# A change to a kernel

A Trainium2 kernel in Tile. Each change is traced through the code before it is run; then its result is given, and at the end why.

## The inputs

From the reference program:

~~~python
D_MODEL = 1024
BATCH = 1
SEQ = 2048
DEPTH = 1
DA_HEADS = 4
DA_HEAD_DIM = 64
DA_V_DIM = 2 * DA_HEAD_DIM
DA_WIDTH = DA_HEADS * DA_V_DIM
QK_WIDTH = DA_HEADS * 2 * DA_HEAD_DIM
FT_GROUPS = 4
FT_GROUP_DIM = 128
FT_WIDTH = FT_GROUPS * FT_GROUP_DIM
MIX_WIDTH = DA_WIDTH + FT_WIDTH
IN_PROJ_WIDTH = 2 * QK_WIDTH + DA_WIDTH + FT_WIDTH
D_FF = 2816
CONV_WIDTH = 3
Q_BLOCK = 128
EPS = 1e-6
SUBLN_EPS = 1e-5
kernel_name = "hybrid_diffattn_fnet_convffn_encoder"
_drawn_inputs = setup_inputs
def setup_inputs(seed: int = 0) -> dict:
    key = jax.random.key(seed)
    ks = jax.random.split(key, 16)
    f32 = jnp.float32
    nrm = lambda k, shape, s: (jax.random.normal(k, shape, f32) * s)
    return {
        "x": jax.random.normal(ks[0], (BATCH, SEQ, D_MODEL), f32),
        "g_mix": 1.0 + nrm(ks[1], (DEPTH, D_MODEL), 0.02),
        "w_in": nrm(ks[2], (DEPTH, D_MODEL, IN_PROJ_WIDTH), D_MODEL ** -0.5),
        "lambda_q1": nrm(ks[3], (DEPTH, DA_HEAD_DIM), 0.1),
        "lambda_k1": nrm(ks[4], (DEPTH, DA_HEAD_DIM), 0.1),
        "lambda_q2": nrm(ks[5], (DEPTH, DA_HEAD_DIM), 0.1),
        "lambda_k2": nrm(ks[6], (DEPTH, DA_HEAD_DIM), 0.1),
        "g_subln": 1.0 + nrm(ks[7], (DEPTH, DA_V_DIM), 0.02),
        "w_ft": nrm(ks[8], (DEPTH, FT_GROUPS, FT_GROUP_DIM, FT_GROUP_DIM), FT_GROUP_DIM ** -0.5),
        "w_out": nrm(ks[9], (DEPTH, MIX_WIDTH, D_MODEL), MIX_WIDTH ** -0.5),
        "g_ffn": 1.0 + nrm(ks[10], (DEPTH, D_MODEL), 0.02),
        "w_up": nrm(ks[11], (DEPTH, D_MODEL, 2 * D_FF), D_MODEL ** -0.5),
        "w_conv": nrm(ks[12], (DEPTH, CONV_WIDTH, 2 * D_FF), CONV_WIDTH ** -0.5),
        "b_conv": nrm(ks[13], (DEPTH, 2 * D_FF), 0.01),
        "w_down": nrm(ks[14], (DEPTH, D_FF, D_MODEL), D_FF ** -0.5),
        "g_final": 1.0 + nrm(ks[15], (D_MODEL,), 0.02),
    }
def setup_inputs(seed=0):
    import zlib
    import numpy as np
    out = dict(_drawn_inputs(seed))
    spreads = {}
    factors = {'lambda_q1': 4.03,
     'lambda_k1': 2.924,
     'lambda_q2': 8.0,
     'g_subln': 5.391,
     'g_ffn': 4.649,
     'b_conv': 8.0,
     'g_final': 2.864}
    for name, (base, spread) in spreads.items():
        noise = np.random.default_rng([zlib.crc32(name.encode()), seed]).standard_normal(out[name].shape)
        drawn = base * np.exp(spread * noise) if base else spread * noise
        out[name] = __import__('jax').numpy.asarray(drawn.astype(out[name].dtype))
    for name, factor in factors.items():
        out[name] = (out[name] * factor).astype(out[name].dtype)
    return out
~~~

## The kernel

This version passes the check below. Parts that the changes do not touch are left out, as marked.

~~~python
import functools
import math
from contextlib import ExitStack
import numpy as np
import concourse.bass as bass
import concourse.tile as tile
from concourse import mybir
from concourse.masks import make_identity
F32 = mybir.dt.float32
F32R = mybir.dt.float32r
F16 = mybir.dt.float16
BF16 = mybir.dt.bfloat16
AF = mybir.ActivationFunctionType
ALU = mybir.AluOpType
PSUM = bass.MemoryType.PSUM
DRAM = bass.MemoryType.DRAM
P = 128
D = 1024
S = 2048
NB = S // P
KB = D // P
# ... lines 22 to 24 left out
DFF = 2816
NF = DFF // P
HALF = 512
# ... lines 28 to 32 left out
DIST = 2 * S - P
PINNED = 2
class Block:
    def __init__(self, ctx, tc, a):
        self.ctx, self.tc, self.nc, self.a = ctx, tc, tc.nc, a
        nc = self.nc
        self.const = ctx.enter_context(tc.tile_pool(name="const", bufs=1))
        self.dram = ctx.enter_context(tc.tile_pool(name="scratch", bufs=1, space=DRAM))
        self.ident = self.const.tile([P, P], F32, name="ident")
        make_identity(nc, self.ident)
        self.mhalf = self.const.tile([P, 2], F32, name="mhalf")
        nc.gpsimd.memset(self.mhalf, -0.5)
        self.ones = self.const.tile([P, 1], F32, name="ones")
        nc.gpsimd.memset(self.ones, 1.0)
        self.fs = self.const.tile([P, H, NB], F32, name="fs")
        self.neglam = self.const.tile([P, 1], F32, name="neglam")
        self.g08 = self.const.tile([P, 1], F32, name="g08")
        dt = lambda name, shape, t=F32R: self.dram.tile(shape, t, name=name)
        self.qd = dt("qd", [H, 2, 2, DH, S])
        self.kd = dt("kd", [H, 2, 2, DH, S])
        self.vd = dt("vd", [NB, P, H, 2, P])
        self.rsd = dt("rsd", [S], F32)
# ... lines 55 to 61 stand in the diff
        kw = {} if space is None else {"space": space}
        if side is not None:
            kw["side"] = side
        return es.enter_context(self.tc.tile_pool(name=name, bufs=bufs, reuse_waits="tile", **kw))
    def split(self, src, hi, lo, scale=None, lo_engine=None, hi_engine=None):
        nc = self.nc
        if scale is None:
            r = nc.scalar.activation(hi, src, AF.Copy)
            return r, (lo_engine or nc.vector).tensor_tensor(lo, src, hi.bitcast(F32), ALU.subtract)
        if hi_engine is None:
            r = nc.scalar.activation(hi, src, AF.Copy, scale=scale)
        else:
            r = hi_engine.tensor_scalar(hi, src, scale, 0.0, ALU.mult, ALU.add)
        return r, nc.vector.scalar_tensor_tensor(lo, src, scale, hi.bitcast(F32), ALU.mult, ALU.subtract)
    def rstd(self, pool, xt, name, jk=None, out=None, behind=None):
        nc = self.nc
        t = pool.tile([P, 3], F32, tag="rs", bufs=3, name=f"{name}_rs")
        if jk is None:
            jk = pool.tile([P, D], BF16, tag="junk", bufs=1, name=f"{name}_j")
        r = nc.scalar.activation(jk, xt, AF.Square, accum_out=t[:, 0:1])
        if behind is not None:
            self.issue_after(r, behind)
        nc.gpsimd.tensor_scalar(t[:, 1:2], t[:, 0:1], 1.0 / D, EPS, ALU.mult, ALU.add)
        out = t[:, 2:3] if out is None else out
        nc.gpsimd.tensor_tensor(out, t[:, 1:2], self.mhalf[:, 0:1], ALU.pow)
        return out
    def transpose_split(self, psum, src, dst, name, behind=None):
        nc = self.nc
        for half in range(2):
            pt = psum.tile([P, HALF], F32, tag="tp", name=f"{name}_{half}")
            for j in range(4):
                c = (half * 4 + j) * P
                r = nc.tensor.transpose(pt[:, j * P:(j + 1) * P], src[:, c:c + P], self.ident)
                if behind is not None:
                    self.issue_after(r, behind)
            v = pt.rearrange("p (j t) -> p j t", j=4)
            for hi, lo, c0, c1 in dst(half * 4, half * 4 + 4):
                last = self.split(v[:, :, c0:c1], hi, lo)
        return last
    def mm3(self, ps, terms, first=True, last=True, again=False):
        mm = functools.partial(self.nc.tensor.matmul, ps, skip_group_check=again)
        n = len(terms)
        for i, (ah, al, bh, bl) in enumerate(terms):
            mm(ah, bh, start=first and i == 0, stop=False)
            mm(ah, bl, start=False, stop=False)
            r = mm(al, bh, start=False, stop=last and i == n - 1)
        return r
    def issue_after(self, r, prev, wait=False):
        kind = mybir.DependencyClass.Sync if wait else mybir.DependencyClass.NoSync
        self.tc.add_manual_dep(
            r.ins, prev.ins.name, mybir.DependencyInfo(kind, mybir.DependencyReason.DATA), reason="order")
        return r
    def in_proj(self, es_u, es_f):
        nc, a = self.nc, self.a
        up = self.pool(es_u, "u", 1, side="right")
        self.up = up
        with ExitStack() as es, ExitStack() as es01:
# ... lines 119 to 130 left out
            def weights(c0, first=False):
                out = []
                for kb in range(KB):
                    if not first:
                        st = w.tile([P, W], F32, tag="wst", bufs=4, name=f"wst{c0}_{kb}")
                        nc.sync.dma_start(st, a["w_in"][kb * P:(kb + 1) * P, c0:c0 + W])
                    else:
                        if kb % 2 == 0:
                            st2 = up.tile([P, 2, W], F32, tag="u", bufs=18, name=f"wst{c0}_{kb}")
# ... lines 140 to 143 left out
                    self.last_hi, self.last_lo = self.split(
                        st, wt[:, 0, :], wt[:, 1, :], gm[:, kb:kb + 1],
                        hi_engine=nc.gpsimd if first and kb % 2 else None)
                    out.append(wt)
                return out
            def natural(wt, tb, name, first=False):
                g, c = tb // 4, slice(tb % 4 * P, tb % 4 * P + P)
                ps = pso.tile([P, HALF], F32, tag="o", name=name)
                if first:
                    for n, (ht, part) in enumerate(((hth, 0), (htl, 0), (hth, 1)) if tb == 0 else ((hth, 0), (hth, 1), (htl, 0))):
                        for kb in range(KB):
                            r = nc.tensor.matmul(ps[:, :W], ht[g][:, kb, c], wt[kb][:, part, :],
                                                 start=n + kb == 0, stop=n == 2 and kb == KB - 1)
                            self.issue_after(r, self.last_busy)
                    return ps[:, :W]
                self.mm3(ps[:, :W], [(hth[g][:, kb, c], htl[g][:, kb, c], wt[kb][:, 0, :], wt[kb][:, 1, :])
                                     for kb in range(KB)])
                return ps[:, :W]
            rs = w.tile([P, NB], F32, name="rs")
            with ExitStack() as esn:
# ... lines 164 to 169 left out
                def stats(tb, behind=None):
                    xt = p.tile([P, D], F32, tag="xt", bufs=3, name=f"xn{tb}")
                    nc.sync.dma_start(xt, a["x"][tb * P:(tb + 1) * P, :])
                    return self.rstd(p, xt, f"n{tb}", xt, out=rs[:, tb:tb + 1], behind=behind)
                busy = pst.tile([P, HALF], F32, tag="tp", name="busy")
# ... lines 175 to 179 left out
                u = [up.tile([P, HALF], F32, tag="u", bufs=18, name=f"u{n}") for n in range(NB)]
                r = {}
                for tb in range(NB):
                    if tb < NB - 1:
# ... lines 184 to 186 left out
                    if tb == NB - 4:
# ... lines 188 to 190 left out
                    if tb >= NB - 3:
                        r[tb - NB + 3] = stats(tb - NB + 3)
                wt = wt2
                for tb in range(NB):
                    if tb + 3 < NB:
# ... lines 196 to 200 left out
            pt = pst.tile([P, HALF], F32, tag="tp", name="rs_t")
            nc.tensor.transpose(pt[:NB, :P], rs, self.ident)
            rt = p.tile([P, HALF], F32, tag="z", bufs=1, name="rt")[:NB, :P]
            nc.vector.tensor_copy(rt, pt[:NB, :P])
            nc.sync.dma_start(self.rsd.rearrange("(n p) -> n p", p=P), rt)
            for b in range(2):
                wt = weights(1024 + b * W)
                for tb in range(NB):
                    ps = natural(wt, tb, f"pv{b}_{tb}")
                    st = p.tile([P, 2, 2, P], F32R, tag="zst", name=f"vst{b}_{tb}")
                    self.split(ps.rearrange("p (h d) -> p h d", h=2), st[:, :, 0, :], st[:, :, 1, :], rs[:, tb:tb + 1])
# ... lines 212 to 216 left out
            for blk, b, gs in ((1, 0, range(4)), (1, 1, range(4)), (0, 0, (0, 1)), (0, 1, (0, 1)),
                               (0, 1, (2,)), (0, 0, (2, 3)), (0, 1, (3,))):
                dst = self.kd if blk else self.qd
                if (blk, b, gs) == (0, 1, (2,)):
                    es01.close()
                    self.fourier_operands(es_f, pst)
                else:
                    wt = weights(blk * HALF + b * W)
                for g in gs:
                    row = p.tile([P, HALF], F32, tag="row", name=f"row{blk}{b}{g}")
                    nc.sync.dma_start(row, self.rsd[g * HALF:(g + 1) * HALF].partition_broadcast(P))
                    for hh in range(2):
                        h, cs = 2 * b + hh, slice(hh * P, hh * P + P)
                        ps = pso.tile([P, HALF], F32, tag="o", name=f"pz{blk}_{h}_{g}")
                        self.mm3(ps, [(wt[kb][:, 0, cs], wt[kb][:, 1, cs], hth[g][:, kb, :], htl[g][:, kb, :])
                                      for kb in range(KB)])
                        st = p.tile([P, 2, HALF], F32R, tag="zst", name=f"zst{blk}_{h}_{g}")
                        z = p.tile([P, HALF], F32, tag="z", bufs=1, name=f"z{blk}_{h}_{g}")
                        nc.vector.scalar_tensor_tensor(
                            z, ps, 1.0 if blk else -1.0 / (math.sqrt(DH) * SLOPES[h]),
                            row, ALU.mult, ALU.mult)
                        self.split(z, st[:, 0, :], st[:, 1, :])
                        for c in range(2):
                            (nc.scalar if blk or gs[-1] < 3 else nc.sync).dma_start(
                                dst[h, c, :, :, g * HALF:(g + 1) * HALF].rearrange("l d t -> d l t").bitcast(F32),
                                st[c * DH:(c + 1) * DH].bitcast(F32))
    def fft16(self, u):
# ... lines 244 to 247 left out
        def new():
            count[0] += 1
            return self.up.tile([P, HALF], F32, tag="u", bufs=18, name=f"ft{count[0]}")
# ... lines 251 to 255 left out
        def stt(x, s, y, op=ALU.add):
# ... lines 257 to 259 left out
        def pair(x, y):
            return tt(x, y, ALU.add), tt(x, y, ALU.subtract)
# ... lines 262 to 272 left out
        f0, im[4] = pair(C[3], C[1])
        yield
        re[0], re[8] = pair(e0, f0)
# ... lines 276 to 303 left out
    def fourier_operands(self, es, pst):
        nc, a = self.nc, self.a
        tp = self.tp = self.pool(es, "ft_t", 1)
        self.cp = self.pool(es, "ft_c", 1)
        self.comp = {}
        self.channel_matrices(tp, pst)
        self.tbl = {}
        for k in range(9):
            c0 = P if k % 8 == 0 else 0
            st = tp.tile([P, 3 * P], F32, tag="si", bufs=2, name=f"tst{k}")
            nc.sync.dma_start(st[:, c0:], a["dft"][k, :, c0:])
            t = tp.tile([P, 2, 3 * P - c0], F32R, name=f"tbl{k}")
# ... lines 316 to 319 left out
    def components(self, pool, gg, k):
        for nm, src in (("r", self.re[k]), ("i", self.im[k])):
            if src is not None:
                t = pool.tile([P, 2, W], F32R, tag=f"c{k}{nm}", name=f"cmp{gg}{k}{nm}")
                self.split(src[:, gg * W:(gg + 1) * W], t[:, 0, :], t[:, 1, :],
                           lo_engine=self.nc.gpsimd if k % 2 else self.nc.vector)
                self.comp[k, nm] = t
    def fourier(self, es, es_u, attention_loads, attention):
        nc, a = self.nc, self.a
        with ExitStack() as esp:
# ... lines 330 to 337 left out
            def positions(g, j):
                cg = slice(g % 2 * P, g % 2 * P + P)
                f = ft[g, j] = fp.tile([P, 2, 3, 2, P], F32R, tag="f", bufs=3, name=f"f{g}_{j}")
                for k in range(3 * j, 3 * j + 3):
# ... lines 342 to 346 left out
                    for nm in ("r", "i"):
                        if (k, nm) in comp:
                            t, b = comp[k, nm], tbl[k, nm]
                            terms.append((t[:, 0, cg], t[:, 1, cg], b[:, 0], b[:, 1]))
                    self.mm3(pb, terms)
                    self.split(pb.rearrange("p (r s) -> p r s", r=2), f[:, 0, k - 3 * j], f[:, 1, k - 3 * j])
            def channels(g, j):
# ... lines 354 to 358 left out
                for r, ps in ((0, pr), (1, pi)):
                    self.mm3(ps[:, :3 * P], [(mx[:, g, 0, r], mx[:, g, 1, r], f[:, 0, :, r, :], f[:, 1, :, r, :])])
                si = self.tp.tile([P, 3 * P], F32, tag="si", bufs=2, name=f"si{g}_{j}")
# ... lines 362 to 395 left out
    KV_AT = {5: ("k", 1), 16: ("v", 1), 20: ("k", 2), 24: ("v", 2), 36: ("k", 3), 41: ("v", 3)}
# ... lines 397 to 421 left out
                pm = pst.tile([P, HALF], F32, tag="tp", name=f"pm{g}")
# ... lines 423 to 425 left out
    def lambdas(self, p, behind):
# ... lines 427 to 439 left out
        nc.vector.tensor_scalar(self.neglam, self.neglam, -LAMBDA_INIT, None, ALU.add)
    def load_q(self, h, n, behind=None):
        qt = self.kp.tile([P, 4, HALF], F32R, tag="q", name=f"q{h}_{n}")
        for r in range(2):
# ... lines 444 to 446 left out
            if behind is not None:
                self.issue_after(load, behind, True)
        return qt
    def out_weights(self, sp, slot, kb, part=0, tag="wost"):
        nc, a = self.nc, self.a
        st = sp.tile([P, D], F32, tag=tag, name=f"wost{kb}")
# ... lines 453 to 455 left out
        for half in range(2):
# ... lines 457 to 460 left out
    def attention_loads(self, es_k):
        kp = self.kp = self.pool(es_k, "at_k", 2, side="right")
        self.k0, self.q0 = self.load_k(0), self.load_q(0, 0)
        self.dist = kp.tile([P, 2 * S], F16, tag="dist", bufs=1, name="dist")
        self.nc.gpsimd.dma_start(self.dist[:, :DIST], self.a["dist"])
    def attention(self, pss):
        nc, a = self.nc, self.a
        with ExitStack() as es:
            sp = self.pool(es, "at_s", 4, side="right")
            zp = self.pool(es, "at_z", 3, side="right")
            neglam, g08, dist = self.neglam, self.g08, self.dist
            units = [(h, i) for h in range(H) for i in range(NB)]
            NU = len(units)
            ks, vs, qs = {0: self.k0}, {}, {(0, 0): self.q0}
            zs, sums, recips, ats, pos = {}, {}, {}, {}, {}
            def scores(n, c, half):
                h, i = units[n]
                if c == 0 and half == 0:
# ... lines 479 to 483 left out
                    kind, head = self.KV_AT.get(n, (None, None))
                    if kind == "k":
                        ks[head] = self.load_k(head)
                    if kind == "v":
                        vs[head] = self.load_v(head)
                    sums[n] = (sp.tile([P, 4], F32, tag="mn", name=f"mn{n}"), sp.tile([P, 2], F32, tag="ss", name=f"ss{n}"))
                    if n % 2 == 0:
                        recips[n // 2] = sp.tile([P, 2, 2], F32, tag="rr", name=f"rr{n}")
                mn, ss = sums[n]
                if half == 0:
                    zs[n, c] = zp.tile([P, S], F32, tag=f"z{c}", name=f"z{n}_{c}")
                zt, qt, kt = zs[n, c], qs[h, i // 4], ks[h]
                ps = pss.tile([P, 1024], F32, tag="s", name=f"s{n}_{c}{half}")
                for l in range(2):
                    for j in range(2):
                        k0 = half * 1024 + j * HALF
                        nc.tensor.matmul(ps[:, j * HALF:(j + 1) * HALF], qt[:, 2 * c + l, i % 4 * P:i % 4 * P + P],
                                         kt[:, c, k0:k0 + HALF], start=l == 0, stop=l == 1)
                d0 = (NB - 1 - i) * P + half * 1024
                m0 = c * 2 + half
                nc.vector.tensor_tensor_reduce(
                    zt[:, half * 1024:(half + 1) * 1024], ps, dist[:, d0:d0 + 1024], SLOPES[h],
                    3.0e38 if half == 0 else mn[:, m0 - 1:m0], ALU.add, ALU.min, mn[:, m0:m0 + 1])
# ... lines 507 to 509 left out
            def combine(n, half):
                z, z1, ss, rr = zs[n, 0], zs[n, 1], sums[n][1], recips[n // 2][:, n % 2, :]
                x = slice(half * 1024, (half + 1) * 1024)
                if half == 0:
                    nc.vector.reciprocal(rr, ss)
                    cfs[n] = sp.tile([P, 1], F32, tag="cf", name=f"cf{n}")
                    nc.vector.tensor_scalar(cfs[n], ss[:, 0:1], neglam[:, 0:1], rr[:, 1:2], ALU.mult, ALU.mult)
                    self.scale_half(0, z1[:, x], cfs[n])
                else:
                    self.scale_half(1, z1[:, x], cfs.pop(n))
                nc.gpsimd.tensor_tensor(z[:, x], z[:, x], z1[:, x], ALU.add)
            def transposes(n, g):
                if n % 2 == 0:
                    ats[n // 2, g] = tp.tile([P, 4, 2, W], F32R, tag="at", name=f"at{n}_{g}")
# ... lines 524 to 530 left out
            def values(pr, kbs):
# ... lines 532 to 535 left out
                self.mm3(pos[pr][:, :W], [(vt[:, kb, 0, :], vt[:, kb, 1, :], ats[pr, kb // 4][:, kb % 4, 0, :],
                                           ats[pr, kb // 4][:, kb % 4, 1, :]) for kb in kbs],
                         first=kbs[0] == 0, last=kbs[-1] == NB - 1)
            def finish(pr, stage):
                h, i = units[2 * pr]
                po, pm = pos[pr][:, :W], pos[pr][:, W:]
                if stage == 0:
# ... lines 543 to 547 left out
                else:
                    osq = outs.pop(pr)
# ... lines 550 to 552 left out
                    f = sp.tile([P, 2], F32, tag="f", name=f"f{pr}")
                    t = sp.tile([P, 2], F32, tag="ft", name=f"ft{pr}")
                    nc.gpsimd.tensor_tensor(f, r0, r0, ALU.mult)
                    nc.vector.tensor_tensor(t, pm[:, 0:2], f, ALU.mult)
                    nc.gpsimd.tensor_scalar(t, t, 1.0 / P, SUBLN_EPS, ALU.mult, ALU.add)
# ... lines 558 to 565 left out
            def shared(name):
                if name not in made:
                    made[name] = self.slot(name, [2, 2, D], f"wo_{name}")
                return made[name]
            def own(tag, bufs, kb):
                return self.kp.tile([P, 1, 2, D], F32R, tag=tag, bufs=bufs, name=f"wo{kb}")
# ... lines 572 to 574 left out
            for kb, load, split, slot, part in (
                    (4, 192, 196, x1, 0), (5, 196, 200, x1, 1), (6, 240, 244, q(6), 0), (7, 252, 256, q(7), 0),
                    (0, 254, 258, x0, 0), (1, 256, 260, x0, 1), (2, 258, 262, lambda: own("dist", 1, 2), 0)):
                for step in (load, split):
                    steps.setdefault(step, []).append((slot, kb, part))
            loading = {}
            LAG, outs, cfs = 2, {}, {}
            for t in range(4 * (NU + LAG + 4)):
                if t < 4 * LAG:
                    yield
                elif t == 4 * LAG:
                    yield
                    tp = self.pool(es, "at_t", 6)
# ... lines 588 to 595 left out
                for args in steps.get(t, ()):
# ... lines 597 to 600 left out
                for stage, lag in enumerate((8, 10)):
                    if v >= lag and (v - lag) % 8 == 0 and (v - lag) // 8 < NU // 2:
                        finish((v - lag) // 8, stage)
# ... lines 604 to 613 left out
    def scale_rows(self, p, pt, h, i, behind=None):
        nc = self.nc
        r = nc.tensor.transpose(pt[:4, :P], self.fs[:, h, i:i + 4], self.ident)
        if behind is not None:
            self.issue_after(r, behind)
        st = p.tile([4, P], F32, tag="fsr", bufs=1, name=f"fsr{h}_{i}")
        nc.vector.tensor_copy(st, pt[:4, :P])
        nc.sync.dma_start(self.fsd[i:i + 4, h], st)
    def norm(self, p, hn, x2, gain, name, jk):
        r = self.rstd(p, x2, name, jk)
        return self.nc.vector.scalar_tensor_tensor(hn, x2, r, gain, ALU.mult, ALU.mult)
    def out_proj(self, pieces):
        nc, a = self.nc, self.a
        with ExitStack() as es:
# ... lines 628 to 633 left out
            def fetch(tb):
# ... lines 635 to 637 left out
                nc.sync.dma_start(fr, self.fsd[tb].partition_broadcast(P))
                raw[tb] = mt, fr
            def load(tb):
                mt, fr = raw.pop(tb)
                ms = []
                nc.gpsimd.tensor_tensor(mt[:, :H], mt[:, :H], fr, ALU.mult)
                for half in (1, 0):
                    m2 = p.tile([P, 4, 2, P], F32R, tag="ms", bufs=4, name=f"ms{tb}_{half}")
                    _, lo = self.split(mt[:, 4 * half:4 * half + 4], m2[:, :, 0, :], m2[:, :, 1, :],
                                       lo_engine=nc.gpsimd if half else None)
                    if half:
                        self.pool_last = lo
                    ms.insert(0, m2)
                x2 = p.tile([P, D], F32, tag="xh", bufs=4, name=f"x2_{tb}")
                nc.sync.dma_start(x2, a["x"][tb * P:(tb + 1) * P, :])
                ready[tb] = ms, x2
            def half(tb, half, between=None):
                ms, x2 = ready[tb]
# ... lines 656 to 658 left out
                ps = pso.tile([P, HALF], F32, tag="o", name=f"o{tb}_{half}")
                mm = self.mm3(ps, [term(kb) for kb in range(H, KB)], last=False)
                if between is not None:
                    between(mm)
                mm = self.mm3(ps, [term(kb) for kb in range(H)], first=False)
                nc.vector.tensor_tensor(x2[:, c], ps, x2[:, c], ALU.add)
                return mm
            def close(tb):
                ms, x2 = ready.pop(tb)
                hn = p.tile([P, D], F32, tag="xh", bufs=4, name=f"hn{tb}")
                if tb < NB - 1:
                    self.norm(p, hn, x2, gffn, f"h{tb}", hn)
                else:
                    t = p.tile([P, 3], F32, tag="rs", bufs=3, name="h_last")
                    cols = [slice(i * HALF, (i + 1) * HALF) for i in range(2)]
                    for i, c in enumerate(cols):
                        nc.scalar.activation(hn[:, c], x2[:, c], AF.Square, scale=1.0 / 32, accum_out=t[:, i:i + 1])
                    nc.gpsimd.tensor_scalar(t[:, 0:1], t[:, 0:1], EPS, 0.0, ALU.add, ALU.add)
                    nc.gpsimd.tensor_tensor(t[:, 1:2], t[:, 1:2], t[:, 0:1], ALU.add)
                    nc.gpsimd.tensor_tensor(t[:, 2:3], t[:, 1:2], self.mhalf[:, 0:1], ALU.pow)
                    for c in cols:
                        nc.vector.scalar_tensor_tensor(hn[:, c], x2[:, c], t[:, 2:3], gffn[:, c], ALU.mult, ALU.mult)
                nc.scalar.dma_start(self.x2d[tb], x2)
                def transposes(behind):
                    for half in range(2):
                        pt = pst.tile([P, HALF], F32, tag="tp", name=f"ht{tb}_{half}")
                        for j in range(4):
                            c = (half * 4 + j) * P
                            r = nc.tensor.transpose(pt[:, j * P:(j + 1) * P], hn[:, c:c + P], self.ident)
                            if behind is not None:
                                self.issue_after(r, behind)
                        hs = p.tile([P, HALF], F32, tag="hs", bufs=2, name=f"hs{tb}_{half}")
                        nc.scalar.activation(hs, pt, AF.Copy)
                        nc.scalar.dma_start(
                            self.htd[4 * half:4 * half + 4, :, tb * P:(tb + 1) * P].rearrange("k p t -> p k t"),
                            hs.rearrange("p (k t) -> p k t", k=4))
# ... lines 695 to 698 left out
            for _ in self.out_weights(w, lambda: w.tile([P, 1, 2, D], F32R, name="wo3"), H - 1, tag="g"):
                pass
            gffn = w.tile([P, D], F32, tag="g", name="gffn")
            nc.scalar.dma_start(gffn, a["g_ffn"].partition_broadcast(P))
            for tb in range(NB):
                if tb + 2 < NB:
# ... lines 705 to 707 left out
                if tb == 3:
                    self.scale_rows(p, pst.tile([P, HALF], F32, tag="tp", name="fsr"), H - 1, NB - 4, mm)
                if tb + 1 < NB:
# ... lines 711 to 718 left out
            close(NB - 1)(None)
    def sums(self, pool, blocks, name, eng, second=False, behind=None):
        nc = self.nc
        x11, x12, x21, x22 = blocks
        new = lambda n: pool.tile([P, HALF], F32, tag="sum", bufs=3, name=f"{name}_{n}")
        t1, t2, t4 = new("t1"), new("t2"), new("t4")
        tt = eng.tensor_tensor
        if not second:
            tt(t1, x21, x22, ALU.add)
            tt(t2, t1, x11, ALU.subtract)
            tt(x21, x11, x21, ALU.subtract)
            tt(t4, x12, t2, ALU.subtract)
            return t1, t2, x21, t4
        r = tt(t1, x21, x11, ALU.subtract)
        if behind is not None:
            self.issue_after(r, behind)
        tt(t2, x22, t1, ALU.subtract)
        tt(x21, x22, x21, ALU.subtract)
        tt(t4, x12, t2, ALU.subtract)
        return t1, t2, x21, t4
    def b_slot(self, i, grp):
        pool = self.big if i < 4 else self.mp
# ... lines 741 to 753 stand in the diff
        nc = self.nc
        st = {}
        def load(kb):
            if kb % 2 == 0:
                t = self.sp.tile([P, 4, HALF], F32, tag="st", bufs=1, name=f"hb0_{kb}")
                st[kb] = [t[:, i] for i in range(4)]
            else:
                t = [self.sp.tile([P, 2, HALF], F32, tag=f"a{i}", bufs=1, name=f"hb0_{kb}{i}") for i in range(2)]
                st[kb] = [t[i // 2][:, i % 2] for i in range(4)]
            for i in range(4):
                nc.sync.dma_start(st[kb][i], self.htd[kb + 4 * (i % 2), :, i // 2 * HALF:(i // 2 + 1) * HALF])
        load(0)
        load(1)
        yield
        for kb in range(4):
            x11, x21, x12, x22 = st[kb]
            t1, t2, t3, t4 = self.sums(self.sp, (x11, x21, x12, x22), f"hs0_{kb}", nc.gpsimd, True, self.pool_last)
            yield
            for n, (o, v) in enumerate(zip(out, (x11, t1, t2, x21))):
                if n == 2:
                    yield
                self.split(v, o[:, 0, kb], o[:, 1, kb])
            nc.gpsimd.dma_start(self.bd[0, :, kb], t3)
            nc.gpsimd.dma_start(self.bd[1, :, kb], t4)
            if kb + 2 < 4:
                load(kb + 2)
            yield
    def stage(self, name):
        self.n_stage += 1
        i = self.n_stage % 2
        pool = self.sp if i or self.mp is None else self.mp
        return pool.tile([P, 4, HALF], F32, tag="st", bufs=1, name=name)
    def ring(self, name):
        i = self.n_ring % 9
        self.n_ring += 1
# ... lines 789 to 828 stand in the diff
        if q == "p1":
            for part, nm in enumerate(("xg", "xv")):
                f = n + NF * part
                xb = p.tile([P, W1], F32, tag=nm, bufs=2, name=f"{nm}{grp}_{n}")
                self.xb[n, nm] = xb
                if grp == 0:
                    nc.gpsimd.memset(xb[:, 0:1], 0.0)
                else:
                    nc.gpsimd.memset(xb[:, W1 - 1:], 0.0)
                    nc.gpsimd.tensor_copy(xb[:, 0:2], self.carry[:, f, :])
        xg, xv = self.xb[n, "xg"], self.xb[n, "xv"]
        copy = lambda o, i: nc.scalar.activation(o, i, AF.Copy)
        add = lambda o, i: nc.vector.tensor_tensor(o, i, o, ALU.add)
        if q == "p1":
            copy(xg[:, c[0]], ps)
        elif q == "p6":
            copy(xg[:, c[1]], ps)
        elif q == "p2":
# ... lines 847 to 853 stand in the diff
        elif q == "p3":
            add(xg[:, c[1]], ps)
            self.conv(grp, n, 0)
            self.gate(grp, n)
    def conv(self, grp, n, part):
        nc, f = self.nc, n + NF * part
        xb = self.xb[n, "xv" if part else "xg"]
        cols = S // 2 - 1 if grp == 0 else S // 2 + 1
        if grp == 0:
            nc.gpsimd.tensor_copy(self.carry[:, f, :], xb[:, S // 2 - 1:S // 2 + 1])
        wc = self.wc
        t = self.tp.tile([P, S // 2 + 1], F32, tag="t", bufs=3, name=f"t{grp}_{f}")
        self.ts[n, part] = t = t[:, :cols]
        nc.scalar.activation(t, xb[:, 1:cols + 1], AF.Identity, bias=wc[:, f, 3:4], scale=wc[:, f, 1:2])
        nc.vector.scalar_tensor_tensor(t, xb[:, 0:cols], wc[:, f, 0:1], t, ALU.mult, ALU.add)
        nc.vector.scalar_tensor_tensor(t, xb[:, 2:cols + 2], wc[:, f, 2:3], t, ALU.mult, ALU.add)
    def gate(self, grp, n):
        nc = self.nc
# ... lines 872 to 929 stand in the diff
        loaded, ops = set(), {}
        at, lat = 0, 0
        def load(i):
# ... lines 933 to 943 stand in the diff
                prep(at)
                at += 1
            while lat < len(slots) and lat <= at + 2:
                load(lat)
                lat += 1
            o = ops.pop(i)
            yield kind, x, n, q, o
    def ffn(self, es_k):
# ... lines 952 to 957 stand in the diff
            self.sp = self.pool(es, "mlp_s", 1)
            self.bops = [self.b_slot(i, 0) for i in range(4)]
            with ExitStack() as est:
                self.out_proj(self.b_pieces(self.bops))
                es_k.close()
                late = self.pool(est, "late", 1)
                mp = self.pool(es, "mlp", 1, side="right")
                self.mp = mp
                psm = self.psm = self.pool(es, "mlp_ps", 8, PSUM)
# ... lines 967 to 974 stand in the diff
                for i in (4, 5, 6):
                    st = late.tile([P, 4, HALF], F32, tag="h", bufs=2, name=f"hb0_{i}")
                    nc.gpsimd.dma_start(st, self.bd[i - 4] if i < 6 else
                                        self.htd[4:8, :, HALF:2 * HALF].rearrange("k p t -> p k t"))
                    for kb in range(4):
                        self.split(st[:, kb], self.bops[i][:, 0, kb], self.bops[i][:, 1, kb])
            self.tp = self.pool(es, "mlp_t", 1)
            item = first
# ... lines 983 to 1010 stand in the diff
            attention = self.attention(self.pool(es_a, "at_ps", 2, PSUM, side="right"))
            self.fourier(es_f, es_u, lambda: self.attention_loads(es_k), attention)
            for _ in attention:
                pass
            es_a.close()
            self.ffn(es_k)
def dft_tables():
    s1 = np.arange(P)[:, None]
    k = np.arange(P)[None, :]
    out = []
    for j in range(9):
        t = 2 * np.pi * ((s1 * (j + 16 * k)) % S) / S
        out.append(np.concatenate([np.sin(t), np.cos(t), -np.sin(t)], 1))
    t = 2 * np.pi * ((s1 * k) % P) / P
    cs = np.stack([np.cos(t), np.sin(t)], 1) / 512.0
    f = lambda z: np.ascontiguousarray(z.astype(np.float32))
    return f(np.stack(out)), f(cs)
def host_inputs(inputs):
    c = np.ascontiguousarray
    g = {n: np.asarray(v) for n, v in inputs.items()}
    dft, cs = dft_tables()
    dist = np.abs(np.arange(P)[:, None] + S - P - np.arange(DIST)[None, :])
    return {
        "x": c(g["x"].reshape(S, D)),
        "xt": c(g["x"].reshape(NB, P, KB, P).transpose(0, 3, 2, 1)),
        "g_mix": c(g["g_mix"].reshape(KB, P).T),
        "w_in": c(g["w_in"].reshape(D, 2048)),
# ... lines 1038 to 1043 left out
        "w_out": c(g["w_out"].reshape(D, D)),
        "g_ffn": c(g["g_ffn"].reshape(D)),
        "w_up": c(g["w_up"].reshape(KB, P, 2, NF, P).transpose(3, 1, 2, 0, 4)),
        "conv": c(np.concatenate([g["w_conv"].reshape(3, 2 * NF, P), g["b_conv"].reshape(1, 2 * NF, P)])
                  .transpose(2, 1, 0)),
        "w_down": c(g["w_down"].reshape(DFF, D)),
        "g_final": c(g["g_final"].reshape(D)),
    }
def kernel(**inputs):
# ... lines 1053 to 1056 left out
    a = {n: nc.dram_tensor(f"in_{n}", v.shape, mybir.dt.from_np(v.dtype), kind="ExternalInput").ap()
         for n, v in arrays.items()}
    a["y"] = nc.dram_tensor("out_y", (S, D), F32, kind="ExternalOutput").ap()
# ... lines 1060 to 1062 left out
    return r.results[0]["out_y"].reshape(1, S, D)
~~~

## The check

Each version is built for the chip and then run in the instruction-level simulator with its race detector on. The run must end, and the outputs must be finite and agree with the reference within bounds. A version can fail by a data race, a semaphore race, a deadlock, NaN or inf, wrong values, a read of memory that it has not written, or a refusal by the build. The simulator fills memory that was never written with NaN and refuses most reads of bytes that still belong to an earlier tile. Tile gives a tile its slot at its first write; tiles of one tag take their slots in the order in which the code first writes them, while other ready work may be reordered; a deadlock over slots is found when the kernel is built.

## Change 1, to the kernel above

~~~diff
--- before.py
+++ after.py
@@ -55,7 +55,7 @@
         self.mixed = dt("mixed", [NB, P, KB, P], F32)
         self.x2d = dt("x2d", [NB, P, D], F32)
         self.htd = dt("htd", [KB, P, S], F32)
-        self.gd = dt("gd", [NF, P, S], F32)
+        self.gd = dt("gd", [NB, P, NF, P], F32)
         self.fsd = dt("fsd", [NB, H, P], F32)
         self.bd = dt("bd", [2, P, 4, HALF], F32)
     def pool(self, es, name, bufs, space=None, side=None):
@@ -741,13 +741,18 @@
         return pool.tile([P, 2, 4, HALF], F32R, tag=f"b{i}", bufs=1, name=f"b{grp}_{i}")
     def b_part(self, grp, kb, out):
         nc = self.nc
-        st = self.stage(f"hb{grp}_{kb}")
-        t0 = grp * S // 2
+        st = [self.mp.tile([P, S // 2 + 3], F32, tag=tag, bufs=2, name=f"hb{grp}_{kb}{tag}")[:, :2 * HALF]
+              .rearrange("p (k c) -> p k c", k=2) for tag in ("xg", "xv")]
         for half in range(2):
-            nc.sync.dma_start(
-                st[:, half::2], self.htd[kb + 4 * half, :, t0:t0 + S // 2].rearrange("p (n t) -> p n t", n=2))
-        x11, x21, x12, x22 = (st[:, i] for i in range(4))
-        t1, t2, t3, t4 = self.sums(self.sp, (x11, x21, x12, x22), f"hs{grp}_{kb}", nc.vector, True)
+            if grp < 2:
+                src = self.htd[kb + 4 * half, :, grp * S // 2:(grp + 1) * S // 2]
+            else:
+                f = self.FT + self.CH * (grp - 2) + kb + 4 * half
+                src = self.a["w_down"][f * P:(f + 1) * P, :]
+            for i in range(2):
+                nc.sync.dma_start(st[i][:, half], src[:, i * HALF:(i + 1) * HALF])
+        x11, x21, x12, x22 = (st[i // 2][:, i % 2] for i in range(4))
+        t1, t2, t3, t4 = self.sums(self.sp, (x11, x21, x12, x22), f"hs{grp}_{kb}", nc.gpsimd, True)
         for o, v in zip(out, (x11, t1, t2, x21, t3, t4, x22)):
             self.split(v, o[:, 0, kb], o[:, 1, kb])
     def b_pieces(self, out):
@@ -789,40 +794,44 @@
         pool = self.sp if i < 2 else self.mp
         return pool.tile([P, 2, HALF], F32R, tag=f"a{i}", bufs=1, name=name)
     PRODUCTS = ("p1", "p5", "p6", "p2", "p7", "p4", "p3")
-    def up_slots(self, grp):
-        out = [(0, "p1")]
-        for n in range(NF):
+    def product_slots(self, kind, x, order):
+        order = list(order)
+        out = [(order[0], "p1")]
+        for i, n in enumerate(order):
             out += [(n, q) for q in ("p5", "p6", "p2", "p7")]
-            if n + 1 < NF:
-                out.append((n + 1, "p1"))
+            if i + 1 < len(order):
+                out.append((order[i + 1], "p1"))
             out += [(n, "p4"), (n, "p3")]
-        return [("up", grp, n, q) for n, q in out]
+        return [(kind, x, n, q) for n, q in out]
     def load_up(self, grp, n):
         st = self.stage(f"wu{grp}_{n}")
         self.nc.sync.dma_start(st.rearrange("p (c k) f -> p c (k f)", c=2),
                                self.a["w_up"][n].rearrange("p c k f -> p c (k f)"))
-        self.wst[grp, n] = st
-    def prep_up(self, grp, n, q):
-        nc = self.nc
-        st = self.wst[grp, n]
+        self.wst["up", grp, n] = st
+    def prep_a(self, kind, grp, n, q):
+        nc = self.nc
+        st = self.wst[kind, grp, n]
         if q == "p1":
             self.wv[grp, n] = dict(p1=st[:, 0], p2=st[:, 1], p4=st[:, 3])
         v = self.wv[grp, n]
         if q == "p5":
-            v["p5"], v["p6"], v["p7"], v["p3"] = self.sums(self.sp, [st[:, i] for i in range(4)], f"ws{grp}_{n}", nc.vector)
-        o = self.ring(f"a{grp}_{n}{q}")
+            v["p5"], v["p6"], v["p7"], v["p3"] = self.sums(self.sp, [st[:, i] for i in range(4)], f"s{kind}{grp}_{n}", nc.vector)
+        o = self.ring(f"a{kind}{grp}_{n}{q}")
         self.split(v[q], o[:, 0], o[:, 1])
         return o
-    def exec_up(self, grp, n, q, o):
-        nc, p = self.nc, self.mp
+    def product(self, q, key, o):
         bank = {"p1": "a", "p6": "a", "p7": "a", "p4": "a", "p5": "d", "p3": "d", "p2": "c"}[q]
         if q in ("p1", "p5", "p2"):
-            self.banks[n, bank] = self.psm.tile([P, HALF], F32, tag="ps", bufs=8, name=f"pu{grp}_{n}{bank}")
-        ps = self.banks[n, bank]
+            self.banks[key, bank] = self.psm.tile([P, HALF], F32, tag="ps", bufs=8, name=f"ps{key}{bank}")
+        ps = self.banks[key, bank]
         b = self.bops[self.PRODUCTS.index(q)]
         ov = o.rearrange("p l (k f) -> p l k f", k=4)
         self.mm3(ps, [(ov[:, 0, k], ov[:, 1, k], b[:, 0, k], b[:, 1, k]) for k in range(4)],
                  first=q in ("p1", "p5", "p2"), again=q in ("p6", "p7", "p4", "p3"))
+        return ps
+    def exec_up(self, grp, n, q, o):
+        nc, p = self.nc, self.mp
+        ps = self.product(q, f"u{grp}_{n}", o)
         W1 = S // 2 + 3
         at = 1 if grp == 0 else 2
         c = [slice(at, at + HALF), slice(at + HALF, at + 2 * HALF)]
@@ -847,7 +856,7 @@
             add(xg[:, c[0]], ps)
         elif q == "p7":
             copy(xv[:, c[1]], ps)
-            add(xv[:, c[1]], self.banks[n, "d"])
+            add(xv[:, c[1]], self.banks[f"u{grp}_{n}", "d"])
         elif q == "p4":
             copy(xv[:, c[0]], ps)
             self.conv(grp, n, 1)
@@ -872,58 +881,91 @@
         gate, val = self.ts.pop((n, 0)), self.ts.pop((n, 1))
         nc.scalar.activation(gate, gate, AF.Silu)
         nc.vector.tensor_tensor(gate, gate, val, ALU.mult)
-        t0 = 0 if grp == 0 else S // 2 - 1
-        nc.sync.dma_start(self.gd[n, :, t0:t0 + gate.shape[1]], gate)
-    def down_slots(self, rnd):
-        return [("down", rnd, n, None) for n in range(NF)]
-    LATE = 8
-    def load_down(self, rnd, n):
+        m = S // 2 - P
+        blocks = lambda b: self.gd[b:b + gate.shape[1] // P, :, n].rearrange("b p c -> p b c")
+        rows = lambda t: t.rearrange("p (b c) -> p b c", c=P)
+        if grp == 0:
+            nc.sync.dma_start(blocks(0), rows(gate[:, :m]))
+            nc.sync.dma_start(self.gd[NB // 2 - 1, :, n, :P - 1], gate[:, m:])
+        else:
+            nc.sync.dma_start(self.gd[NB // 2 - 1, :, n, P - 1:], gate[:, 0:1])
+            nc.sync.dma_start(blocks(NB // 2), rows(gate[:, 1:]))
+    FT, CH = 6, 8
+    def load_fil(self, rnd, n):
         nc = self.nc
         st = self.stage(f"wd{rnd}_{n}")
         nc.sync.dma_start(st[:, 0:2].rearrange("p i c -> p (i c)"), self.a["w_down"][n * P:(n + 1) * P, :])
-        nc.sync.dma_start(st[:, 2], self.gd[n, :, rnd * HALF:(rnd + 1) * HALF])
-        self.wst[2 + rnd, n] = st
-    def prep_down(self, rnd, n, late=None):
-        nc = self.nc
-        st = self.wst.pop((2 + rnd, n))
+        nc.sync.dma_start(st[:, 2].rearrange("p (b c) -> p b c", b=4),
+                          self.gd[4 * rnd:4 * rnd + 4, :, n].rearrange("b p c -> p b c"))
+        self.wst["fil", rnd, n] = st
+    def prep_fil(self, rnd, n, dst=None):
+        st = self.wst.pop(("fil", rnd, n))
         out = []
         for i in (2, 0, 1):
-            o = self.ring(f"d{rnd}_{n}_{i}") if late is None else late[i]
+            o = self.ring(f"d{rnd}_{n}_{i}") if dst is None else dst[i]
             self.split(st[:, i], o[:, 0], o[:, 1])
             out.append(o)
         return out
-    def down_mm(self, rnd, tb, half, n, o):
+    def fil_mm(self, rnd, tb, half, n, o):
         if n == 0:
             self.dps[tb, half] = self.psm.tile([P, HALF], F32, tag="ps", bufs=8, name=f"pd{rnd}_{tb}{half}")
         g, w = o[0], o[1 + half]
         c = slice(tb * P, (tb + 1) * P)
-        return self.mm3(self.dps[tb, half], [(g[:, 0, c], g[:, 1, c], w[:, 0], w[:, 1])],
-                        first=n == 0, last=n == NF - 1)
-    def down_out(self, rnd, tb, half):
-        nc = self.nc
-        if (rnd, tb) not in self.x2:
-            x2 = self.x2[rnd, tb] = self.tp.tile([P, D], F32, tag="t", bufs=3, name=f"y{rnd}_{tb}")
-            nc.sync.dma_start(x2, self.x2d[4 * rnd + tb])
-        x2 = self.x2[rnd, tb]
+        self.mm3(self.dps[tb, half], [(g[:, 0, c], g[:, 1, c], w[:, 0], w[:, 1])], first=n == 0, last=n == self.FT - 1)
+    def residual(self, pool, tag, bufs, blk, name):
+        x2 = pool.tile([P, S // 2 + 3], F32, tag=tag, bufs=bufs, name=name)[:, :D]
+        self.nc.sync.dma_start(x2, self.x2d[blk])
+        return x2
+    def leave(self, x2, blk, final, name):
+        nc = self.nc
+        if final:
+            jk = self.sp.tile([P, D], BF16, tag="sum", bufs=3, name=f"sq{name}")
+            self.norm(self.tp, x2, x2, self.gfin, name, jk)
+        nc.sync.dma_start(self.a["y"][blk * P:(blk + 1) * P, :] if final else self.x2d[blk], x2)
+    def fil_out(self, rnd, tb, half, x2, final):
         c = slice(half * HALF, (half + 1) * HALF)
-        nc.vector.tensor_tensor(x2[:, c], self.dps[tb, half], x2[:, c], ALU.add)
+        self.nc.vector.tensor_tensor(x2[:, c], self.dps[tb, half], x2[:, c], ALU.add)
         if half == 1:
-            t0 = (4 * rnd + tb) * P
-            jk = self.sp.tile([P, D], BF16, tag="sum", bufs=3, name=f"sq{rnd}_{tb}")
-            self.norm(self.tp, x2, x2, self.gfin, f"y{rnd}_{tb}", jk)
-            nc.sync.dma_start(self.a["y"][t0:t0 + P, :], x2)
-    def exec_down(self, rnd, n, o):
+            self.leave(x2, 4 * rnd + tb, final, f"r{rnd}_{tb}")
+    def exec_fil(self, rnd, n, o):
         if n == 0:
-            self.gfin = self.mp.tile([P, D], F32, tag="xv", bufs=2, name=f"gfin{rnd}")
-            self.nc.scalar.dma_start(self.gfin, self.a["g_final"].partition_broadcast(P))
+            self.bops = [self.b_slot(i, rnd + 1) for i in range(7)]
+            for kb in range(4):
+                self.b_part(rnd + 1, kb, self.bops)
         for tb in range(4):
             for half in range(2):
-                self.down_mm(rnd, tb, half, n, o)
-            if n == NF - 1:
+                self.fil_mm(rnd, tb, half, n, o)
+            if n == self.FT - 1:
+                x2 = self.residual(self.tp, "t", 3, 4 * rnd + tb, f"r{rnd}_{tb}")
                 for half in range(2):
-                    self.down_out(rnd, tb, half)
+                    self.fil_out(rnd, tb, half, x2, False)
+    def load_dn(self, ch, rnd):
+        f0 = self.FT + self.CH * ch
+        st = self.stage(f"g{ch}_{rnd}")
+        for i in range(2):
+            self.nc.sync.dma_start(st[:, 2 * i:2 * i + 2].rearrange("p k (f c) -> p (k f) c", c=P),
+                                   self.gd[2 * rnd + i, :, f0:f0 + self.CH])
+        self.wst["dn", ch, rnd] = st
+        self.x2[ch, rnd] = [self.residual(self.mp, tag, 2, 2 * rnd + i, f"r{ch}_{rnd}{i}")
+                            for i, tag in enumerate(("xg", "xv"))]
+    def exec_dn(self, ch, rnd, q, o):
+        nc, key = self.nc, f"d{ch}_{rnd}"
+        if ch == 1 and self.gfin is None:
+            self.gfin = self.tp.tile([P, S // 2 + 1], F32, tag="t", bufs=3, name="gfin")[:, :D]
+            nc.scalar.dma_start(self.gfin, self.a["g_final"].partition_broadcast(P))
+        ps = self.product(q, key, o)
+        xs = self.x2[ch, rnd]
+        adds = {"p1": [(0, 0, ps)], "p6": [(0, 1, ps)], "p2": [(0, 0, ps)], "p4": [(1, 0, ps)], "p3": [(0, 1, ps)],
+                "p7": [(1, 1, ps), (1, 1, self.banks.get((key, "d")))]}.get(q, [])
+        for i, half, v in adds:
+            x = xs[i][:, half * HALF:(half + 1) * HALF]
+            nc.vector.tensor_tensor(x, v, x, ALU.add)
+        if q in ("p4", "p3"):
+            i = int(q == "p4")
+            blk = 2 * rnd + i
+            self.leave(xs[i], blk, ch == 1 and blk < 12, f"{ch}_{blk}")
     def flow(self, slots):
-        need = [1 if s[0] == "up" else 3 for s in slots]
+        need = [3 if s[0] == "fil" else 1 for s in slots]
         loads = {}
         for i, (kind, x, n, q) in enumerate(slots):
             loads.setdefault((kind, x, n), i)
@@ -933,11 +975,11 @@
             kind, x, n, q = slots[i]
             if (kind, x, n) not in loaded:
                 loaded.add((kind, x, n))
-                (self.load_up if kind == "up" else self.load_down)(x, n)
+                {"up": self.load_up, "fil": self.load_fil, "dn": self.load_dn}[kind](x, n)
         def prep(i):
             kind, x, n, q = slots[i]
             load(i)
-            ops[i] = self.prep_up(x, n, q) if kind == "up" else self.prep_down(x, n)
+            ops[i] = self.prep_fil(x, n) if kind == "fil" else self.prep_a(kind, x, n, q)
         self.ahead = self.ahead_n = 0
         for i, (kind, x, n, q) in enumerate(slots):
             while at < len(slots) and at <= i + 3 and sum(need[i:at + 1]) <= 9:
@@ -952,6 +994,7 @@
         nc, a = self.nc, self.a
         with ExitStack() as es:
             self.n_stage = self.n_ring = 0
+            self.gfin = None
             self.mp = None
             self.wst, self.wv, self.banks, self.xb, self.ts, self.dps, self.x2 = {}, {}, {}, {}, {}, {}, {}
             self.big = self.pool(es, "big", 1)
@@ -967,8 +1010,10 @@
                 wc = self.wc = mp.tile([P, 2 * NF, 4], F32, name="wc")
                 nc.scalar.dma_start(wc, a["conv"])
                 self.carry = mp.tile([P, 2 * NF, 2], F32, name="carry")
-                slots = self.up_slots(0) + self.down_slots(0) + self.up_slots(1) + [
-                    s for r in (1, 2, 3) for s in self.down_slots(r)][:3 * NF - self.LATE]
+                fil = lambda r: [("fil", r, n, None) for n in range(self.FT)]
+                slots = (self.product_slots("up", 0, range(NF)) + fil(0) + self.product_slots("up", 1, range(NF)) + fil(1)
+                         + self.product_slots("dn", 0, range(NB // 2)) + fil(2)
+                         + self.product_slots("dn", 1, (6, 7, 0, 1, 2, 3, 4, 5)))
                 flow = self.flow(slots)
                 first = next(flow)
                 self.bops += [self.b_slot(i, 0) for i in range(4, 7)]
@@ -983,28 +1028,23 @@
             while item is not None:
                 kind, x, n, q, o = item
                 if kind == "up":
-                    if (x, n, q) == (1, 0, "p1"):
-                        self.banks.clear()
                     self.exec_up(x, n, q, o)
+                elif kind == "fil":
+                    self.exec_fil(x, n, o)
                 else:
-                    self.exec_down(x, n, o)
-                    if x == 0:
-                        if n == 0:
-                            self.bops = [self.b_slot(i, 1) for i in range(7)]
-                        if n % 4 == 2 and n // 4 < 4:
-                            self.b_part(1, n // 4, self.bops)
+                    self.exec_dn(x, n, q, o)
                 item = next(flow, None)
-            lb = [self.b_slot(i, 2).rearrange("p l q c -> p q l c") for i in range(6)]
-            lo = {}
-            for i in range(self.LATE):
-                n = NF - self.LATE + i
-                self.load_down(3, n)
-                lo[n] = self.prep_down(3, n, [lb[(3 * i + j) // 4][:, (3 * i + j) % 4] for j in range(3)])
+            lb = [self.b_slot(i, 4).rearrange("p l q c -> p q l c") for i in range(5)]
+            ops = {}
+            for n in range(self.FT):
+                self.load_fil(3, n)
+                ops[n] = self.prep_fil(3, n, [lb[(3 * n + j) // 4][:, (3 * n + j) % 4] for j in range(3)])
+            xs = [self.residual(self.mp, ("xg", "xv")[tb % 2], 2, 12 + tb, f"r3_{tb}") for tb in range(4)]
             for tb in range(4):
                 for half in range(2):
-                    for n in range(NF - self.LATE, NF):
-                        self.down_mm(3, tb, half, n, lo[n])
-                    self.down_out(3, tb, half)
+                    for n in range(self.FT):
+                        self.fil_mm(3, tb, half, n, ops[n])
+                    self.fil_out(3, tb, half, xs[tb], True)
     def run(self):
         with ExitStack() as es_k, ExitStack() as es_a, ExitStack() as es_u, ExitStack() as es_f:
             self.in_proj(es_u, es_f)
~~~

### Trace

**Step 1. Inventory, in diff order.**
- `gd` becomes `[NB, P, NF, P]`: token block, channel, channel block, token.
- `b_part` stages in `mp` tags `xg`/`xv` (bufs 2) instead of `st`, sums on gpsimd, and for grp 2 and 3 reads `w_down`.
- `product_slots`, `prep_a` and `product` generalise the up-projection's seven products; `wst` and `banks` get new keys.
- `gate` stores `gd` by blocks.
- `fil` does channel blocks 0..5 directly; `dn` does 6..13 and 14..21 by seven products over pairs of token blocks.
- Partial results go through `x2d`; `gfin` moves to `tp` tag `t`.
- `flow`, the slot list and the tail (round 3 in `b_slot(i, 4)`) follow.

**Step 2. `gd` writes.** Group 0: `cols` = 1023, m = 896. `blocks(0)` covers 1023//128 = 7 blocks, 896 tokens; then `gd[7, :, n, :127]` takes `gate[:, 896:]`, 127 columns. Group 1: 1025 columns; column 0 is token 1023 and goes to `gd[7, :, n, 127:]`; 1025//128 = 8 blocks take the other 1024. All 2048 tokens are written once, with matching shapes.

**Step 3. `gd` reads.** `fil(0)` reads blocks 0..3, channels 0..5, all written in `up(0)`. `fil(1)` reads blocks 4..7, including token 1023 from `up(1, n)`. Lookahead reaches only a few slots, and channels 0..5 are finished long before `up(1, 21)`. `dn(0, 0)` is first loaded during `fil(1)`, after all of `up(1)` has been issued. Reads follow writes in the code, so Tile draws the edges on this DRAM tile.

**Step 4. Are the product operands in the right quadrants?** For `b_part`, `st[i][:, half]` holds column half i and contraction half `half`. So `x11, x21, x12, x22` are (0,0), (0,1), (1,0), (1,1), matching the old `st[:, half::2]` layout. For grp 2, `f` = 6 + kb + 4·half covers 6..13; for grp 3, 14..21.

On the stationary side, `load_dn` puts eight channel blocks of token block 2·rnd+i into `st[:, 2i:2i+2]`: blocks 0..3 in `st[2i]`, 4..7 in `st[2i+1]`. That is A(i, k-half), as `w_up` gives. `ov[:, 0, k]` is channel × token, the required lhsT. The contractions agree.

**Step 5. Product outputs.** Bank a runs p1, +p6, +p7, +p4; d is p5, +p3; c is p2. Up uses C11 = p1 + c, C12 = (p1+p6) + d at p3, C22 = a at p7 + p5, C21 = a at p4. `adds` gives the same: (0,0) p1 and p2; (0,1) p6 and p3; (1,1) p7 and d; (1,0) p4. The d read at p7 is issued before p3 accumulates into it. Each add has one PSUM input, as the Trainium skill requires for VectorE. `banks.get` returns None before p5, but only the p7 list uses it, after p5 exists. xs[0] is last altered at p3 and xs[1] at p4, where `leave` is called.

**Step 6. Does each token block get every contribution exactly once?** Blocks 0..3 get fil(0), 4..7 fil(1), 8..11 fil(2), 12..15 fil(3). All get dn(0) and dn(1). dn(1) runs 6, 7, 0..5: blocks 12..15 go back to `x2d` because `blk < 12` fails, and the tail finishes them. Blocks 0..11 are finalised in dn(1), after fil(2). Every `y` row is stored once.

**Step 7. Stale `x2d` through prefetch?** In a product run, `at` reaches i+4 and `lat` admits i+6. Around fil(1), with need 3, at n=1 slot i+5 is dn(0,0), which reads blocks 0 and 1 from fil(0). Blocks 4 and 5 (dn(0,2)) load far after fil(1) has ended. dn(1,6) loads in fil(2) and reads blocks stored at dn(0,6). dn(1,4), blocks 8 and 9, loads after fil(2). No read precedes its store in code order.

**Step 8. `xg`/`xv` slots, the riskiest place.** One run: p1(0)=0, p5..p7=1..4, p1(1)=5, p4(0)=6, p3(0)=7, p5(1)=8, p1(2)=12. Slot 12 loads at i=6, before p4(0) and p3(0) execute. So `residual` for round n+2 is the third tile with two bufs while round n still needs adds and a store. Can that deadlock?

The n+2 load waits for the release of n. The release needs p4/p3(n): their operands are slots 6 and 7, already prepared by then, their matmuls and adds need nothing from n+2, and the store in `leave` is ready once the adds and, for a final block, the norm finish. That store sits on sync behind the waiting load in code order, but it is not a first write of the tag, so other ready work may pass the blocked load. No dependency runs from n+2 back to n; no cycle is seen.

**Step 9. `b_part` against the same tags.** At fil n=0 the loads reach n=5 only, so no dn residual has been created when the four kb pairs take slots; dn's come from n=1 on. Previous holders (`xb`, or dn(0,7)'s residuals) have all their accesses earlier in code. Tags b0..b6 are rewritten only after the last matmul of the preceding product group is issued; `fil_mm` reads only ring tiles.

**Step 10. `sum` tag.** dn(1) creates `jk` at p4(n), i=6, when p5(n+1)'s t1, t2, t4 exist. Slots 8 and 9, the splits of t1 and t2, are already issued, so t1 frees for that `jk` and t2 or the first `jk` for p3's. The next triple is slot 15, after p3(n+1) is prepared at 14. The tag closes without a cycle. On gpsimd, the new sums read and write SBUF only, so that operand rule holds.

**Step 11. Ring and PSUM.** A fil slot needs 3 of 9 ring tiles, and `sum(need[i:at+1]) <= 9` still bounds it. fil fills eight PSUM banks after product banks' last use; products hold at most six, three per key. fil's `first` is n=0 and `last` n=5.

**Step 12. Keys, `t` and space.** `wv[0,0]` is reused by dn after up is finished; `wst` carries the kind. `t` grows from 1025 to 1027 fp32: 4100 and 4108 bytes both pad to 4128, so no growth. `gfin` holds one `t` slot to the end; fil(2)'s residuals precede it and nothing later in dn or the tail takes `t`. It is loaded before the first `leave` with `final`.

**Step 13. Tail.** Five b slots give 20 parts for 18 operands, the largest index 17. Four residuals use two `xg` and two `xv` slots. `self.gfin` is live, and rows 12..15 go to `y`.

**Step 14. Weighing.** The riskiest access is the early `residual` load with two bufs, closed by operands already prepared and a store free to pass it. Next is accuracy: seven-product arithmetic on two-part operands now also in down, the form up already takes; coarser, but small. The forecast is a pass.

Verdict before the run: it passes the check (chance of passing: 79 in 100).

### Result

The version passed the check.

## Why change 1 passed

A near version deadlocked:

~~~text
DeadlockException: Deadlock detected!
Tile xv1_2_16272 (needed by I-16273, InstMemset from kernel.py::844) is waiting for a slot of tag 'xv' of pool 'mlp' (bufs=2); all of that tag's slots are held by xv1_0_16034, xv1_1_16130.
Tile xg1_2_16269 (needed by I-16270, InstMemset from kernel.py::844) is waiting for a slot of tag 'xg' of pool 'mlp' (bufs=2); all of that tag's slots are held by xg1_0_16031, xg1_1_16127.
Tile hb1_2_15848 (needed by I-15849, InstDMACopy from kernel.py::751) is waiting for a slot of tag 'st' of pool 'mlp' (bufs=1); all of that tag's slots are held by wu1_0_15765.
[cut]
~~~

From that version to this one:

~~~diff
--- before.py
+++ after.py
@@ -742,5 +742,6 @@
     def b_part(self, grp, kb, out):
         nc = self.nc
-        st = self.stage(f"hb{grp}_{kb}")
+        st = [self.mp.tile([P, S // 2 + 3], F32, tag=tag, bufs=2, name=f"hb{grp}_{kb}{tag}")[:, :2 * HALF]
+              .rearrange("p (k c) -> p k c", k=2) for tag in ("xg", "xv")]
         for half in range(2):
             if grp < 2:
@@ -749,6 +750,7 @@
                 f = self.FT + self.CH * (grp - 2) + kb + 4 * half
                 src = self.a["w_down"][f * P:(f + 1) * P, :]
-            nc.sync.dma_start(st[:, half::2], src.rearrange("p (n t) -> p n t", n=2))
-        x11, x21, x12, x22 = (st[:, i] for i in range(4))
+            for i in range(2):
+                nc.sync.dma_start(st[i][:, half], src[:, i * HALF:(i + 1) * HALF])
+        x11, x21, x12, x22 = (st[i // 2][:, i % 2] for i in range(4))
         t1, t2, t3, t4 = self.sums(self.sp, (x11, x21, x12, x22), f"hs{grp}_{kb}", nc.gpsimd, True)
         for o, v in zip(out, (x11, t1, t2, x21, t3, t4, x22)):
@@ -929,4 +931,6 @@
         if n == 0:
             self.bops = [self.b_slot(i, rnd + 1) for i in range(7)]
+            for kb in range(4):
+                self.b_part(rnd + 1, kb, self.bops)
         for tb in range(4):
             for half in range(2):
@@ -936,6 +940,4 @@
                 for half in range(2):
                     self.fil_out(rnd, tb, half, x2, False)
-        if n < 4:
-            self.b_part(rnd + 1, n, self.bops)
     def load_dn(self, ch, rnd):
         f0 = self.FT + self.CH * ch
@@ -949,5 +951,5 @@
     def exec_dn(self, ch, rnd, q, o):
         nc, key = self.nc, f"d{ch}_{rnd}"
-        if ch == 1 and not self.gfin:
+        if ch == 1 and self.gfin is None:
             self.gfin = self.tp.tile([P, S // 2 + 1], F32, tag="t", bufs=3, name="gfin")[:, :D]
             nc.scalar.dma_start(self.gfin, self.a["g_final"].partition_broadcast(P))
~~~

The likeliest break was slot order around the `b_part` blocks in `exec_fil`. In the near version `b_part` took `self.stage(...)`, one call per trip (`if n < 4`). At n = 1 the lookahead loads slot i+5 = 6, which is `up(1, 0)`. So `wu1_0` takes its stage before `hb1_1` and `hb1_2`, and by the alternation `hb1_2` needs the same one-slot `st` of `mlp`. The message names this: `hb1_2` waits on `wu1_0`.

The closing leg is not in the printed part of the message, which is cut, but is likely the `sum` tag (bufs 3). `hs1_2`'s sums come earlier in code than `up(1, 0)`'s, which are prepared at n = 4. They need `hb1_2`, while `wu1_0` is released only after its own sums and splits. The blocked `xg1_2` and `xv1_2` would follow from that.

Here all four `b_part` calls run at n = 0, when loads reach only fil n = 5. Their staging is `tag in ("xg", "xv")`, whose earlier holders have all their accesses earlier in code. No later product group's stage or sums precedes them. The deciding rule, one tag first written in code order, is the builder's stated slot rule. The `self.gfin is None` hunk plays no part in the message.

On a chip. No chip run of this version is shown, and a pass in the simulator leaves that open.

The trace in hindsight. The forecast was right. Step 9 decided it: "At fil n=0 the loads reach n=5 only" recounts correctly, since three fil slots use the 9 ring tiles, `at` is 3 and `lat` admits slot 5. It did not ask how the block's `sum` tiles rank against the next group's, the likely other leg of the near deadlock.

One false phrase, in step 9: "`fil_mm` reads only ring tiles". In the tail it reads parts of `b_slot(i, 4)` through `lb`; the conclusion survives, since those slots are filled after the last product group. Step 13's "rows 12..15" are token blocks 12..15, which are rows 1536..2047 of `y`; its conclusion holds.

The result settles, for the checker, step 8's doubt about early `residual` loads and step 14's about seven-product accuracy. No step rested on left-out lines.

To carry over. When an operand-building block shares a one-slot staging tag with prefetched loads, list the first writes of every shared tag in code order, temporaries included, and check that no prefetched tile must wait for work that comes after the block and itself depends on the block, by data or by the order of first writes in a shared tag.
